# A change to a kernel

A Trainium2 kernel in raw Bass. Each change is traced through the code before it is run; then its result is given, and at the end why.

## The inputs

From the reference program:

~~~python
D_MODEL = 2048
BATCH = 1
SEQ = 256
DEPTH = 1
N_MIXERS = 3
GRID_W = 64
BRANCH_W = D_MODEL
NORM_EPS = 1e-6
POOL_WINDOWS = (2, 4, 8, 16)
N_POOL_GROUPS = 4
POOL_GROUP_DIM = BRANCH_W // N_POOL_GROUPS
GLA_HEADS = 4
GLA_KEY_W = D_MODEL // 2
GLA_VAL_W = BRANCH_W
GLA_DK = GLA_KEY_W // GLA_HEADS
GLA_DV = GLA_VAL_W // GLA_HEADS
GLA_LOWRANK = 16
GLA_TAU = 16.0
GLA_CHUNK = 64
ATTN_HEAD_DIM = 128
ATTN_HEADS = BRANCH_W // ATTN_HEAD_DIM
ATTN_KV_HEADS = 4
ATTN_GROUP = ATTN_HEADS // ATTN_KV_HEADS
ATTN_Q_W = ATTN_HEADS * ATTN_HEAD_DIM
ATTN_KV_W = ATTN_KV_HEADS * ATTN_HEAD_DIM
ATTN_BLOCK = 128
ROPE_AXIS_DIM = ATTN_HEAD_DIM // 2
ROPE_THETA = 10000.0
DEPTH_2 = 2
CHUNK = 64
N_MIXERS_2 = 2
EPS = 1e-6
A_HEADS = 16
A_HEAD_DIM = 128
A_INNER = A_HEADS * A_HEAD_DIM
CONV_K = 4
B_HEADS = 16
B_HEAD_DIM = 128
B_INNER = B_HEADS * B_HEAD_DIM
LEFT_CHUNKS = 8
BAND = (LEFT_CHUNKS + 1) * CHUNK
REL_CLIP = 256
_drawn_inputs = setup_inputs
def setup_inputs(seed=0):
    out = dict(first_inputs(seed))
    for name, value in second_inputs(seed + 1).items():
        if name != "x":
            out[name + "_2"] = value
    return out
def setup_inputs(seed=0):
    import zlib
    import numpy as np
    out = dict(_drawn_inputs(seed))
    spreads = {}
    factors = {'b_mod': 3.402,
     'norm_w_2': 3.201,
     'a_out_norm_w_2': 5.351,
     'b_q_norm_w_2': 8.0,
     'b_k_norm_w_2': 8.0}
    for name, (base, spread) in spreads.items():
        noise = np.random.default_rng([zlib.crc32(name.encode()), seed]).standard_normal(out[name].shape)
        drawn = base * np.exp(spread * noise) if base else spread * noise
        out[name] = __import__('jax').numpy.asarray(drawn.astype(out[name].dtype))
    for name, factor in factors.items():
        out[name] = (out[name] * factor).astype(out[name].dtype)
    return out
~~~

## The kernel

This version passes the check below. Parts that the changes do not touch are left out, as marked.

~~~python
from contextlib import ExitStack
import numpy as np
import concourse.bass as bass
from concourse import mybir
F32 = mybir.dt.float32
F32R = mybir.dt.float32r
ACT = mybir.ActivationFunctionType
ALU = mybir.AluOpType
P = 128
D = 2048
T = 256
KT = D // P
GC = 512
GM = GC // P
SLAB_K = 2
SLABS = KT // SLAB_K
RAW_SLOTS = 4
# ... lines 18 to 24 left out
PAD = 8
# ... lines 26 to 29 left out
REACH = T // 2 + PAD
PAIRS = BATCH * (T + P)
GATES = 2 * KT
G_GRP, G_WOUT, G_A, G_AOUT, G_B, G_BOUT, G_END = 0, 4, 8, 24, 28, 44, 48
# ... lines 34 to 40 stand in the diff
O_H = KT
O_Z = O_H + 4
O_A = O_Z + KT
O_AO = O_A + 4
# ... lines 45 to 50 left out
class Num:
    def __init__(self, c, var=None, mul=0):
        self.c, self.var, self.mul = c, var, mul
    def __add__(self, k):
        return Num(self.c + k, self.var, self.mul)
    def times(self, k):
        return Num(self.c * k, self.var, self.mul * k)
    @property
    def v(self):
        return self.c if self.var is None or self.mul == 0 else self.var * self.mul + self.c
class Own:
    def __init__(self, main):
        self.main, self.count, self.steps, self.loop_of = main, {}, [], None
    def also(self, sem):
        self.count[sem.name] = self.count.get(sem.name, Num(0)) + 1
        return sem
    def up(self, sem):
        self.also(sem)
        self.steps.append((sem, self.count[sem.name]))
        return sem
    def last(self, k=1):
        sem, n = self.steps[-k]
        return sem, n.v
    def reset(self):
        self.steps = [(self.main, self.count[self.main.name])]
    def enter(self, i, per):
        for s, k in per.items():
            self.count[s.name] = Num(self.count.get(s.name, Num(0)).c, i, k)
        self.loop_of = (dict(self.count), per)
        self.reset()
    def leave(self, times):
        was, per = self.loop_of
        rose = {n: self.count[n].c - was.get(n, Num(0)).c for n in self.count}
        told = {s.name: k for s, k in per.items()}
        assert {n: k for n, k in rose.items() if k} == told, (rose, told)
        for n in self.count:
            self.count[n] = Num(was[n].c + was[n].mul * times)
        self.reset()
# ... lines 89 to 108 stand in the diff
        top = [nc.sbuf_base + (-nc.sbuf_base) % 64]
        def at(name, shape, dtype, offset=None):
            size = int(np.prod(shape[1:])) * 4
            if offset is None:
                offset = top[0]
                top[0] += size + (-size) % 32
            return nc.alloc_sbuf_tensor_at(name, shape, dtype, offset=offset)
        def sem(name):
            return ctx.enter_context(nc.semaphore(name))
        raw = at("raw", [P, RAW_SLOTS, SLAB_K * GC], F32)
        w_hi_at = top[0]
        w_hi = at("w_hi", [P, HL_SLOTS, SLAB_K * GC], F32R)
        w_lo_at = top[0]
        w_lo = at("w_lo", [P, HL_SLOTS, SLAB_K * GC], F32R)
        a_at = top[0]
        a_hi = at("a_hi", [P, KT, T], F32R)
# ... lines 125 to 132 left out
        t0_at = top[0]
        t0 = at("t0", [P, 8 * REACH], F32)
        t1 = at("t1", [P, 4 * T], F32)
        t2 = at("t2", [P, 4 * T], F32)
# ... lines 137 to 154 left out
        row_max = at("row_max", [P, 2, BATCH], F32)
        row_sum = at("row_sum", [P, 2, BATCH], F32)
        conv_now = at("conv_now", [P, GM * 4], F32)
        assert top[0] <= nc.sbuf_usable_end, top[0]
# ... lines 159 to 167 stand in the diff
        dec_t = at("dec_t", [P, PAIRS], F32, a_at + 8192)
        gu_t = at("gu_t", [P, PAIRS], F32, a_at + 14336)
        l_t = at("l_t", [P, PAIRS], F32, a_at + 20480)
        a_t = at("a_t", [P, PAIRS], F32, a_at + 26624)
# ... lines 172 to 188 left out
        v_n = at("v_n", [P, 2, GC], F32, vo_at + 8 * PAIRS)
        acc = ctx.enter_context(nc.psum_tensor("acc", [P, 2, 4 * T], F32))
        misc = ctx.enter_context(nc.psum_tensor("misc", [P, 2048], F32))
        ident = consts[:, C_ID:C_ID + P]
        ones = consts[:, C_ONE:C_ONE + P]
# ... lines 194 to 202 left out
        s_raw = [sem(f"s_raw{i}") for i in range(RAW_SLOTS)]
        s_hi = sem("s_hi")
        s_lo = sem("s_lo")
        s_gate = sem("s_gate")
        s_used = sem("s_used")
        s_free = sem("s_free")
        s_opnd = sem("s_opnd")
        s_tmp = sem("s_tmp")
        s_rnd = sem("s_rnd")
# ... lines 212 to 218 stand in the diff
        s_u_sum = sem("s_u_sum")
        s_utok = sem("s_utok")
        s_window = sem("s_window")
        s_pool = sem("s_pool")
# ... lines 223 to 228 left out
        s_silu_c = sem("s_silu_c")
        s_sq = sem("s_sq")
        s_sums = sem("s_sums")
# ... lines 232 to 299 left out
        s_pv = sem("s_pv")
        s_zb = sem("s_zb")
        s_y = sem("s_y")
# ... lines 303 to 309 stand in the diff
                    sp.wait_ge(s_mod_used, mod_before(i) + 1)
                elif i >= 28:
                    sp.wait_ge(s_pool, 2 if i == 28 else 4)
                slot = MOD_SLOT[i]
                to = mod_ring[:, slot] if slot < MOD_SLOTS else mod_late[:, slot - MOD_SLOTS]
                sp.dma_start(to, mod_w[i]).then_inc(s_mod[slot], 16)
            def u_piece(kt, half):
                slot = 2 * (kt % 4) + half
                if kt >= 4:
                    sp.wait_ge(s_u_used[half], kt - 3)
                row = (2 * kt + half) * P
                sp.dma_start(u_ring[:, slot], weights[row:row + P, :]).then_inc(s_u[slot], 16)
# ... lines 322 to 341 stand in the diff
                if kt < 4:
# ... lines 343 to 372 stand in the diff
            for k, tile in enumerate((inv, inv_t)):
                for half in range(2):
                    for b in range(4):
                        at_ = (half * 4 + b) * HEADS
                        dst = inv_d[k][32 * b:32 * b + 32, half].rearrange("s h t -> h s t")
# ... lines 378 to 384 stand in the diff
                sp.dma_start(out_d[:, 4 * j:4 * j + 4], vo[:, 4 * j:4 * j + 4]).then_inc(s_outs[j], 16)
            for j in range(4):
                sp.wait_ge(s_outs[j], 16)
        @block.gpsimd
        def _(pool):
            pool.dma_start(consts[:], consts_d).then_inc(s_con, 16)
            pool.memset(small[:, 0:1], EPS).then_inc(s_eps, 1)
# ... lines 392 to 397 stand in the diff
            up_tile = up[:, 0:P].unsqueeze(1).to_broadcast([P, BATCH, P])
            pool.wait_ge(s_ab_dve, 6)
            for i in range(4):
# ... lines 401 to 438 left out
            def dense(out, compact):
                o = out[:, 0:8 * P].rearrange("p (n b t) -> p n b t", n=8, b=4)
                c = compact[:].rearrange("p (n t) -> p n t", n=8).unsqueeze(2).to_broadcast([P, 8, 4, 32])
                pool.tensor_tensor(o, c, block_mask.unsqueeze(1).to_broadcast([P, 8, 4, 32]), ALU.mult
# ... lines 443 to 449 left out
            def off_diagonal(col):
                mask = consts[:, col:col + P].unsqueeze(1).to_broadcast([P, BATCH, P])
                for half in range(2):
                    src = (l_x[:, 0:BATCH * T].rearrange("p (h t) -> p h t", h=BATCH)[:, :, 0:P] if half == 0 else
                           l_x[:, BATCH * T:PAIRS].rearrange("p (h t) -> p h t", h=BATCH))
                    out = t2[:, half * BATCH * P:(half + 1) * BATCH * P].rearrange("p (h t) -> p h t", h=BATCH)
                    pool.tensor_tensor(out, src, mask, ALU.mult).then_inc(s_dense, 1)
            for j in range(4):
# ... lines 458 to 462 left out
                if j == 0:
# ... lines 464 to 466 left out
                    dense(t1, xc)
# ... lines 468 to 481 left out
                if j < 3:
# ... lines 483 to 485 left out
                    dense(t1, xc)
# ... lines 487 to 499 left out
        def _(pe):
# ... lines 501 to 510 left out
            def by_token(out, kt, end, wh, wl, xh, xl):
                for half in range(2):
                    to, t = out[:, half * GC:(half + 1) * GC], slice(half * P, (half + 1) * P)
# ... lines 514 to 517 left out
            def group(free, n0, par, slot0, hi, lo, kt0=0, slabs=SLABS, ready=None,
                      fillers=None, products=by_channel):
                if free is not None:
                    pe.wait_ge(s_free, free.v)
                for s in range(slabs):
                    slot = (slot0 + s) % HL_SLOTS
                    pe.wait_ge(s_lo, (n0 + (s + 1)).v)
                    for kk in range(SLAB_K):
                        kt = s * SLAB_K + kk
                        if ready and (kt == 0 or ready(kt) != ready(kt - 1)):
                            pe.wait_ge(s_opnd, ready(kt))
                        row = slice(kk * GC, (kk + 1) * GC)
                        last = products(acc[:, par], kt, kt == slabs * SLAB_K - 1, w_hi[:, slot, row],
                                        w_lo[:, slot, row], hi[:, kt0 + kt], lo[:, kt0 + kt])
# ... lines 532 to 534 left out
            def partition_sums(src, out, first=True, last=True):
                for k in range(4):
                    ins = nc.tensor.matmul(out, ones, src[:, k * T:(k + 1) * T],
                                           start=first and k == 0, stop=last and k == 3)
                if last:
                    ins.then_inc(s_stat, 1)
            def bank(b):
                return acc[:, b // 2, b % 2 * GC:(b % 2 + 1) * GC] if b < 4 else misc[:, (b - 4) * GC:(b - 3) * GC]
            def pair_of_banks(j):
                return acc[:, j] if j < 2 else misc[:, (j - 2) * 2 * GC:(j - 1) * 2 * GC]
            def u_part(kt, j):
                for half in range(2):
                    last = nc.tensor.matmul(bank(2 * j + half), vo[:, kt, half * P:(half + 1) * P],
                                            u_ring[:, 2 * (kt % 4) + j // 2, j % 2 * GC:(j % 2 + 1) * GC],
# ... lines 549 to 557 left out
            def row_sums():
                pe.wait_ge(s_sums, 1)
                for half in range(2):
                    for k in range(4):
                        at_ = 2 * GC + T + half
                        nc.tensor.matmul(misc[:, at_:at_ + 1], t0[:, k * T + half * P:k * T + (half + 1) * P],
                                         ones[:, 0:1], start=k == 0, stop=k == 3)
                partition_sums(t0, misc[:, 2 * GC:2 * GC + T])
            def pool_windows(j):
# ... lines 567 to 570 left out
                for m in range(GM):
                    ch = slice(m * P, (m + 1) * P)
                    nc.tensor.matmul(out[:, m * T:m * T + REACH], u_tok[:, j, 0, ch], window[:, j, 0],
                                     start=m % 2 == 0, stop=False, skip_group_check=True)
                    last = nc.tensor.matmul(out[:, (m + 1) * T - REACH:(m + 1) * T], u_tok[:, j, 1, ch],
# ... lines 576 to 586 stand in the diff
                u_part(kt, 2)
            row_sums()
            u_first(4)
            pe.wait_ge(s_root, 1)
# ... lines 591 to 613 left out
            def g_half(part, j):
                if part == 0:
                    pe.wait_ge(s_pooled, j + 1)
                for s in range(HALF_SLABS):
                    n = (part * 4 + j) * HALF_SLABS + s
                    slot = n % HL_SLOTS
                    pe.wait_ge(s_lo, n + 1)
                    for kk in range(SLAB_K):
                        kt = part * KT // 2 + s * SLAB_K + kk
                        if j == 0:
                            pe.wait_ge(s_opnd, kt + 1)
                        row = slice(kk * GC, (kk + 1) * GC)
                        last = by_channel(pair_of_banks(j), kt, kt == KT - 1, w_hi[:, slot, row], w_lo[:, slot, row],
                                          a_hi[:, kt], a_lo[:, kt])
# ... lines 628 to 636 left out
            def early_sums():
                pe.wait_ge(s_sums, 4)
                partition_sums(t3, misc[:, 0:T], last=False)
                pe.wait_ge(s_sums, 5)
                partition_sums(t4, misc[:, 512:512 + T], last=False)
            for j in range(4):
                g = Num(G_WOUT + j)
                group(g + (-1), slab_of(g), j % 2, N_WOUT % HL_SLOTS, a_hi, a_lo,
                      ready=lambda kt: O_H + kt // 4 + 1, fillers={6: early_sums} if j == 3 else None)
            def last_sums():
# ... lines 647 to 649 left out
                partition_sums(t1, misc[:, 512:512 + T], first=False)
            def operand_b(kt):
                return O_Z + kt + 1
            def pairs(lhs, rhs, done, also=None):
                for h in range(BATCH):
                    k = h * T
                    nc.tensor.matmul(misc[:, k:k + T], lhs(h, 0), rhs(h, 0, T), start=True, stop=also is None)
# ... lines 657 to 661 left out
            def head_sums(n, src, at_=0):
                pe.wait_ge(s_sq2, n.v)
                for h in range(BATCH):
                    last = nc.tensor.matmul(misc[:, at_ + h * T:at_ + (h + 1) * T], ones, src[:, h * T:(h + 1) * T],
# ... lines 666 to 790 left out
            def early_sums_b():
                pe.wait_ge(s_sums, 7)
                partition_sums(t3, misc[:, 0:T], last=False)
            for j in range(4):
                g = Num(G_AOUT + j)
                group(g + (-1), slab_of(g), j % 2, 0, a_hi, a_lo, ready=lambda kt: O_A + kt // 4 + 1,
                      fillers={0: {0: lambda: head_sums(Num(12), t4, 1024)}, 3: {6: early_sums_b}}.get(j))
# ... lines 798 to 806 left out
            def turn(c, i, mul):
                return Num(c + 3 * mul) if i is None else Num(c, i, mul)
            def scores(i):
                pe.wait_ge(s_bn, turn(2, i, 2).v)
                for h in range(BATCH):
                    k = h * T
                    nc.tensor.matmul(misc[:, k:k + T], t2[:, k + P:k + T], t0[:, k:k + T], start=True, stop=True)
                    at_ = BATCH * T + h * P
                    last = nc.tensor.matmul(misc[:, at_:at_ + P], t2[:, k:k + P], t0[:, k:k + P],
# ... lines 816 to 836 left out
            def key_value_gate(i):
                g = Num(G_B + 1, i, 4) if i is not None else Num(G_B + 13)
# ... lines 839 to 854 left out
            for j in range(4):
                g = Num(G_BOUT + j)
                group(g + (-1), slab_of(g), j % 2, 0, a_hi, a_lo, ready=lambda kt: O_B + kt // 4 + 1)
        def wide(t, k0=0):
            return t[:, k0:k0 + 4].rearrange("p k t -> p (k t)")
# ... lines 860 to 862 left out
        def _(act):
            own = Own(s_hi)
            def hi_parts(n, count):
                for k in range(count):
# ... lines 867 to 873 stand in the diff
                        act.wait_ge(s_used, (m + (1 - HL_SLOTS)).v)
                    nc.scalar.activation(w_hi[:, m.c % HL_SLOTS], raw[:, q.c % RAW_SLOTS],
                                                 ACT.Copy).then_inc(own.up(s_hi), 1)
            def round_tiles(out, src, ready, bias=None):
                act.wait_ge(s_tmp, ready)
                if bias is None:
                    ins = nc.scalar.activation(out, src, ACT.Copy)
                else:
                    ins = nc.scalar.activation(out, src, ACT.Identity, bias=bias)
                ins.then_inc(own.up(s_rnd), 1)
# ... lines 884 to 889 left out
            def modulated(kt):
                act.wait_ge(s_mod_used, scale_at(kt) + 1)
                if kt % 4 == 0:
                    act.wait_ge(s_x[kt // 4], 16)
                nc.scalar.activation(vo[:, kt], xres[:, kt], ACT.Copy, scale=modv[:, KT + kt:KT + kt + 1]
                                     ).then_inc(own.up(s_hu), 1)
            def squares(j):
# ... lines 897 to 899 left out
                nc.scalar.activation((t0, t1, t2, t1)[j][:, 0:4 * T], wide(xres, 4 * j), ACT.Square
                                     ).then_inc(own.up(s_sq), 1)
            def operand_a(kt):
                round_tiles(a_hi[:, kt], tiles(t2)[:, kt % 4], kt + 1, bias=modv[:, kt:kt + 1])
            def u_by_token(j):
                act.wait_ge(s_u_sum, j + 1)
                for half in range(2):
                    src = acc[:, j] if j < 2 else misc[:, (j - 2) * 2 * GC:(j - 1) * 2 * GC]
                    nc.scalar.activation(u_tok[:, j, half], src[:, half * GC:(half + 1) * GC], ACT.Copy,
                                         scale=roots[:, T + half:T + half + 1]
                                         ).then_inc(own.up(s_utok if half else s_act), 1)
            def pooled_hi(j):
                act.wait_ge(s_pool, j + 1)
                if j % 2 == 0:
                    act.wait_ge(s_mod_used, shift_at(8 if j == 0 else 11) + 1)
                src = acc[:, j] if j < 2 else misc[:, (j - 2) * 2 * GC:(j - 1) * 2 * GC]
                nc.scalar.activation(wide(b_hi, 4 * j), src, ACT.Copy).then_inc(own.up(s_pool_hi), 1)
            def gate_g(j):
# ... lines 918 to 925 stand in the diff
                squares(kt)
            modulated(4)
            act.wait_ge(s_stat, 1)
            rsqrt(roots[:], misc[:, 2 * GC:2 * GC + T + 2], s_root, scale=1.0 / D)
            modulated(5)
# ... lines 931 to 956 stand in the diff
            pooled_hi(3)
            for kt in range(12, KT):
                operand_a(kt)
                hi_parts(Num(kt - 4), 1)
            hi_parts(Num(12), 15)
            for j in range(4):
# ... lines 963 to 969 stand in the diff
                if j == 2:
                    act.wait_ge(s_ab, 16)
                    nc.scalar.activation(ab_hi[:], ab_raw[:], ACT.Copy).then_inc(own.up(s_ab_hi), 1)
# ... lines 973 to 977 left out
                if j >= 2:
                    act.wait_ge(s_sums, 2 * j - 1)
                plain, weighed = (t3, t4) if j == 0 else (t0, t1)
                nc.scalar.activation(plain[:, 0:4 * T], wide(xres, 4 * j), ACT.Square).then_inc(own.up(s_sq), 1)
# ... lines 982 to 986 left out
                if j == 3:
                    hi_parts(n, 3)
                    act.wait_ge(s_stat, 2)
                    rsqrt(r1, misc[:, 0:T], s_root, scale=1.0 / D)
                    act.wait_ge(s_var2, 1)
                    rsqrt(r2[:], r2[:], s_root, scale=1.0 / D)
                hi_parts(n + 3 if j == 3 else n, 5 if j == 3 else SLABS)
# ... lines 994 to 1009 left out
            def norm_inputs(g):
                act.wait_ge(s_taps, (g + (1 - G_A)).v)
                nc.scalar.activation(t1[:, 0:4 * T], t0[:, 0:4 * T], ACT.Silu).then_inc(own.up(s_act), 1)
                act.wait_ge(*own.last())
                nc.scalar.activation(t2[:, 0:4 * T], t1[:, 0:4 * T], ACT.Square).then_inc(own.up(s_sq2), 1)
            with act.Fori(0, 4) as i:
                own.enter(i, {s_tap: 8, s_act: 4, s_sq2: 2, s_rinv: 2, s_e: 1, s_hi: 16})
                for k, power in ((0, log_q), (1, 0.0)):
# ... lines 1018 to 1020 left out
                    hi_parts(n, 2)
                    norm_inputs(g)
                    hi_parts(n + 2, 2)
                    act.wait_ge(s_nrm, Num(1 + k, i, 2).v)
                    rsqrt(t3[:], misc[:, 0:1024], s_rinv, power=power)
                    hi_parts(n + 4, 3)
# ... lines 1027 to 1029 left out
                    hi_parts(n + 7, 1)
                own.leave(4)
            def solve_copies(j, step):
                out = {0: (t3[:], misc[:, 0:1024]),
# ... lines 1034 to 1037 left out
                       7: (wide(vo, BATCH * j), misc[:, 0:1024])}
                if step == 2:
                    act.wait_ge(s_solve_pe, 8 * j + 3)
                    nc.scalar.activation(t3[:], misc[:, 0:1024], ACT.Copy).then_inc(own.up(s_solve_act), 1)
                    nc.scalar.activation(wide(vo, BATCH * j), misc[:, 1024:2048], ACT.Copy
                        ).then_inc(own.up(s_solve_act), 1)
                elif step in out:
                    act.wait_ge(s_solve_pe, 8 * j + step + 1)
                    nc.scalar.activation(*out[step], ACT.Copy).then_inc(own.up(s_solve_act), 1)
            for g in range(G_A + 8, G_AOUT):
# ... lines 1048 to 1052 left out
                else:
                    nc.scalar.activation(t4[:], wide(vo, BATCH * j), ACT.Square).then_inc(own.up(s_sq2), 1)
                for k in range(8):
# ... lines 1056 to 1065 left out
                    if j >= 0 and k == (2 if last else 6):
                        act.wait_ge(s_zr, j + 1)
                        nc.scalar.activation(t4[:], t4[:], ACT.Silu).then_inc(own.up(s_zs), 1)
                    if j >= 0 and k == (3 if last else 7):
                        round_tiles(wide(a_hi, 4 * j), wide(vo, 4 * j), T_A + 1 + j)
                    hi_parts(n + k, 1)
                if g >= G_A + 11 and g < G_AOUT - 1:
                    solve_copies(j + 1, 7)
            nc.scalar.activation(ones_r[:], ones, ACT.Copy).then_inc(own.up(s_ones), 1)
            for j in range(4):
# ... lines 1076 to 1079 left out
                if j >= 2:
                    act.wait_ge(s_sums, 4 + j)
                nc.scalar.activation((t3 if j == 0 else t0)[:, 0:4 * T], wide(xres, 4 * j), ACT.Square
                    ).then_inc(own.up(s_sq), 1)
                n = slab_of(Num(G_AOUT + j)) + AHEAD
                if j == 3:
                    hi_parts(n, 3)
                    act.wait_ge(s_stat, 4)
                    rsqrt(r1, misc[:, 0:T], s_root, scale=1.0 / D)
                    hi_parts(n + 3, 3)
                    act.wait_ge(s_rt, 1)
                    nc.scalar.activation(r_tok[:], misc[:, 512:514], ACT.Copy).then_inc(own.up(s_rtok), 1)
                    hi_parts(n + 6, 2)
                else:
                    hi_parts(n, SLABS)
            with act.Fori(0, 4) as i:
                own.enter(i, {s_act: 10, s_sq2: 2, s_sqh: 2, s_rinv: 2, s_vn: 1, s_prob: 1, s_ptc_act: 1, s_zb: 1,
                              s_rnd: 1, s_hi: 32})
                for k, power in ((0, log_q), (1, 0.0)):
# ... lines 1099 to 1105 left out
                    nc.scalar.activation(t1[:, 0:4 * T], t0[:, 0:4 * T], ACT.Square).then_inc(own.up(s_sq2), 1)
                    act.wait_ge(*own.last())
                    nc.scalar.activation(sq_hi[:], t1[:, 0:4 * T], ACT.Copy).then_inc(own.up(s_sqh), 1)
                    hi_parts(n, 4)
                    act.wait_ge(s_nrm, Num(13 + k, i, 2).v)
                    rsqrt(t3[:], misc[:, 0:1024], s_rinv, scale=1.0 / P, power=power)
                    hi_parts(n + 4, 4)
# ... lines 1113 to 1116 left out
                for half in range(2):
                    nc.scalar.activation(v_n[:, half], acc[:, 0, half * GC:(half + 1) * GC], ACT.Copy,
                                         scale=r_tok[:, half:half + 1]).then_inc(own.up(s_vn if half else s_act), 1)
                hi_parts(n, 2)
# ... lines 1121 to 1129 left out
                hi_parts(n + 2, 4)
# ... lines 1131 to 1133 left out
                hi_parts(n + 6, 2)
                g = g + 1
                act.wait_ge(s_zbr, Num(1, i, 1).v)
                nc.scalar.activation(t1[:, 0:4 * T], t1[:, 0:4 * T], ACT.Silu).then_inc(own.up(s_zb), 1)
                hi_parts(slab_of(g) + AHEAD, 2)
                act.wait_ge(s_tmp, Num(T_B + 1, i, 1).v)
                nc.scalar.activation(a_hi[:, bass.ds(i * 4, 4)].rearrange("p k t -> p (k t)"),
                                             t1[:, 0:4 * T], ACT.Copy).then_inc(own.up(s_rnd), 1)
                hi_parts(slab_of(g) + (AHEAD + 2), 6)
                own.leave(4)
            for j in range(4):
                hi_parts(slab_of(Num(G_BOUT + j)) + AHEAD, SLABS)
        @block.vector
        def _(dve):
            own = Own(s_lo)
            def summed(tile, weight, col, start, out, done):
                nc.vector.tensor_tensor_reduce(out=tile, in0=tile, in1=weight, scale=1.0, scalar=start,
# ... lines 1151 to 1170 stand in the diff
                            dve.wait_ge(s_u_used[m.c % 2], KT - 3 + m.c // 2)
                        else:
                            dve.wait_ge(s_u_sum, 2 if m.c % 2 == 0 else 4)
                    dve.wait_ge(s_hi, (m + 1).v)
# ... lines 1175 to 1182 stand in the diff
                    ins = nc.vector.tensor_tensor(out_lo, src, hi.bitcast(F32), ALU.subtract)
                else:
                    ins = nc.vector.scalar_tensor_tensor(out=out_lo, in0=src, scalar=bias, in1=hi.bitcast(F32),
                                                         op0=ALU.add, op1=ALU.subtract)
                ins.then_inc(own.up(s_opnd), 1)
# ... lines 1188 to 1194 left out
            def scaled(out, src, scalar, row, done=None):
                nc.vector.scalar_tensor_tensor(out=out, in0=src, scalar=scalar, in1=row,
                                                       op0=ALU.mult, op1=ALU.mult
                                                           ).then_inc(own.up(done or s_dve), 1)
            def mod_column(i, col):
# ... lines 1200 to 1202 left out
                summed(tile, silu_b[:], col, vecs[:, V_BMOD + col:V_BMOD + col + 1], modv[:, col:col + 1], s_mod_used)
            def scale_column(kt):
                mod_column(scale_at(kt), KT + kt)
            def shift_column(kt):
                mod_column(shift_at(kt), kt)
            def normed(kt):
                if kt == 0:
                    dve.wait_ge(s_root, 1)
                scaled(tiles(t2)[:, kt % 4], xres[:, kt], modv[:, KT + kt:KT + kt + 1], r1, s_tmp)
            def operand_a(kt):
                dve.wait_ge(s_mod_used, shift_at(kt) + 1)
                lo_tiles(a_lo[:, kt], tiles(t2)[:, kt % 4], a_hi[:, kt], kt + 1, bias=modv[:, kt:kt + 1])
            def pooled_lo(j):
                dve.wait_ge(s_pool_hi, j + 1)
                src = acc[:, j] if j < 2 else misc[:, (j - 2) * 2 * GC:(j - 1) * 2 * GC]
                nc.vector.tensor_tensor(wide(b_lo, 4 * j), src, wide(b_hi, 4 * j).bitcast(F32), ALU.subtract
                                        ).then_inc(own.up(s_pooled), 1)
            def add_squares(j):
# ... lines 1221 to 1223 left out
                add(t0[:, 0:4 * T], t0[:, 0:4 * T], (t0, t1, t2, t1)[j][:, 0:4 * T], done=s_sums if j == 3 else None)
# ... lines 1225 to 1227 left out
            dve.wait_ge(s_silu_c, 1)
            dve.wait_ge(*own.last())
            for kt in range(3):
                scale_column(kt)
            add_squares(1)
            scale_column(3)
# ... lines 1234 to 1264 stand in the diff
            operand_a(11)
            lo_parts(Num(6), 2)
            for j in range(1, 4):
                pooled_lo(j)
            for kt in range(12, KT):
                shift_column(kt)
                normed(kt)
                lo_parts(Num(kt - 4), 1)
                operand_a(kt)
# ... lines 1274 to 1280 stand in the diff
                    scaled(tiles(z)[:, m], acc[:, j % 2, m * T:(m + 1) * T],
                           vecs[:, V_PSC + 4 * j + m:V_PSC + 4 * j + m + 1], vo[:, 4 * j + m],
                           done=s_tmp if m == 3 else None)
                lo_tiles(wide(a_lo, 4 * j), z[:, 0:4 * T], wide(a_hi, 4 * j), O_H + 1 + j)
                dve.sem_inc(own.also(s_free), 1)
                lo_parts(Num(N_GRP + 9 + 2 * j), 2)
            lo_parts(Num(N_WOUT + 9), 6)
            for j in range(4):
                dve.wait_ge(s_used, slab_of(Num(G_WOUT + j + 1)).c)
                dve.wait_ge(*own.last())
                dve.wait_ge(s_gate, 8 * (j + 1))
# ... lines 1292 to 1300 left out
                if j in (1, 2):
                    dve.wait_ge(s_sq, 4 + 5 * j + 1)
                    add(t3[:], t3[:], t0[:, 0:4 * T], done=s_sums)
                    dve.wait_ge(s_sq, 4 + 5 * j + 5)
                    add(t4[:], t4[:], t1[:, 0:4 * T], done=s_sums)
                n = slab_of(Num(G_WOUT + j)) + AHEAD
                if j == 3:
                    lo_parts(n, 3)
# ... lines 1309 to 1320 left out
                lo_parts(n + 3 if j == 3 else n, 5 if j == 3 else SLABS)
# ... lines 1322 to 1326 left out
            dtb = vecs[:, V_DTB:V_DTB + HEADS].unsqueeze(1).to_broadcast([P, 2, HEADS])
# ... lines 1328 to 1340 left out
            nc.vector.scalar_tensor_tensor(
                out=decay[:].rearrange("p (a h) -> p a h", a=2), in0=halves[0], scalar=-1.0,
                in1=ab_t[:, 4, 0:HEADS].unsqueeze(1).to_broadcast([P, 2, HEADS]), op0=ALU.mult, op1=ALU.mult
                    ).then_inc(own.up(s_ab_dve), 1)
            def by_root(out, par, root, done):
                ins = nc.vector.tensor_tensor(tiles(out), tiles(acc[:, par]),
                                              root.unsqueeze(1).to_broadcast([P, GM, T]), ALU.mult)
                ins.then_inc(own.up(done), 1)
                dve.wait_ge(*own.last())
                dve.sem_inc(own.also(s_free), 1)
            def other_taps(g, par, to, src):
# ... lines 1352 to 1358 left out
                for d in range(1, 4):
                    for m in range(GM):
# ... lines 1361 to 1363 left out
                        ins = nc.vector.scalar_tensor_tensor(out=out, in0=src[:, m * T:(m + 1) * T - d],
                                                             scalar=conv_now[:, 4 * m + 3 - d:4 * m + 4 - d],
                                                             in1=out, op0=ALU.mult, op1=ALU.add)
                        ins.then_inc(own.up(s_taps if (d, m) == (3, GM - 1) else s_dve), 1)
# ... lines 1368 to 1397 left out
            def invert(s):
                below = 31 - s
                tmp = prod[:, 0:below * (s + 1)].rearrange("p (t c) -> p t c", t=below)
                row = inv[:, s, 0:s + 1].unsqueeze(1).to_broadcast([P, below, s + 1])
# ... lines 1402 to 1478 left out
            with dve.Fori(0, 4) as i:
                own.enter(i, {s_free: 4, s_qs: 2, s_zbr: 1, s_sql: 2, s_bn: 2, s_biased: 1, s_max: 1, s_pn: 1, s_ptc_dve: 1, s_tmp: 1,
                              s_opnd: 1, s_dve: 6, s_lo: 32})
                for k, (out, w) in enumerate(((t2, V_QNW), (t0, V_KNW))):
# ... lines 1483 to 1487 left out
                    nc.vector.tensor_tensor(sq_lo[:], t1[:, 0:4 * T], sq_hi[:].bitcast(F32), ALU.subtract
                                            ).then_inc(own.up(s_sql), 1)
                    lo_parts(n, 5)
                    dve.wait_ge(s_rinv, Num(13 + k, i, 2).v)
                    scaled(out[:, 0:4 * T], t0[:, 0:4 * T], vecs[:, w:w + 1], t3[:], done=s_bn)
                    lo_parts(n + 5, 2)
# ... lines 1494 to 1508 left out
                    lo_parts(n + 7, 1)
# ... lines 1510 to 1512 left out
                lo_parts(n, 3)
# ... lines 1514 to 1516 left out
                for half, at_, w in halves_of_pairs():
                    p = by_head(p_t, at_, w)
                    add(p, p, row_sum[:, half].unsqueeze(2).to_broadcast([P, BATCH, w]), ALU.mult,
                        done=None if half else s_pn)
                lo_parts(n + 3, 3)
# ... lines 1522 to 1524 left out
                lo_parts(n + 6, 2)
                n = n + SLABS
                dve.wait_ge(s_used, slab_of(Num(G_B + 4, i, 4)).v)
                by_root(t1, 1, r1, s_zbr)
                dve.wait_ge(s_zb, Num(1, i, 1).v)
                dve.wait_ge(s_pv, Num(1, i, 1).v)
                add(t1[:, 0:4 * T], t1[:, 0:4 * T], misc[:, 0:4 * T], ALU.mult, done=s_tmp)
                lo_parts(n, 2)
                dve.wait_ge(s_rnd, Num(O_B + 1, i, 1).v)
                nc.vector.tensor_tensor(
                    a_lo[:, bass.ds(i * 4, 4)].rearrange("p k t -> p (k t)"), t1[:, 0:4 * T],
                    a_hi[:, bass.ds(i * 4, 4)].rearrange("p k t -> p (k t)").bitcast(F32), ALU.subtract
                        ).then_inc(own.up(s_opnd), 1)
                lo_parts(n + 2, 6)
                own.leave(4)
            for j in range(4):
                dve.wait_ge(s_used, slab_of(Num(G_BOUT + j + 1)).c)
                add(wide(vo, 4 * j), acc[:, j % 2], wide(xres, 4 * j), done=s_y)
                dve.sem_inc(own.also(s_free), 1)
                lo_parts(slab_of(Num(G_BOUT + j)) + AHEAD, SLABS)
def slabs(m, groups):
    k = m.shape[0]
    cols = np.stack([m[:, c:c + GC] for c in groups])
    s = cols.reshape(len(groups), k // (SLAB_K * P), SLAB_K, P, GC).transpose(0, 1, 3, 2, 4)
    return s.reshape(-1, P, SLAB_K * GC)
def channels(v):
    return v.reshape(-1, P).T
def build_stream(i):
    w_in = i["pool_w_in"][0]
    u = w_in[:, :D].reshape(U_PIECES // 2, P, 2, D // 2).transpose(0, 2, 1, 3).reshape(U_PIECES, P, D // 2)
    g = slabs(w_in, [D + GC * j for j in range(4)]).reshape(4, 2, HALF_SLABS, P, SLAB_K * GC)
    g = g.transpose(1, 0, 2, 3, 4).reshape(-1, P, SLAB_K * GC)
    gate = i["w_mod"][0][:, 2 * D:].T.reshape(KT, P, 2, D // 2).transpose(0, 2, 1, 3).reshape(GATES, P, D // 2)
    grp = np.concatenate([slabs(i["pool_w_grp"][0, j], [0]) for j in range(4)])
    quarters = [GC * j for j in range(4)]
    a = i["a_w_in_2"][0]
    order_a = [c for j in range(4) for c in (GC * j, D + GC * j)]
    order_a += [2 * D + GC * j for j in range(4)] + [3 * D + GC * j for j in range(4)]
    order_b = [k * D + GC * j for j in range(4) for k in range(4)]
# ... lines 1564 to 1571 stand in the diff
    return np.stack([blocks[which, k] for _, which, k in order])
def build_window():
    w = np.zeros((4, T, T), np.float32)
    for j, width in enumerate(WINDOWS):
# ... lines 1576 to 1579 left out
    return np.stack([w[:, :P, :REACH], w[:, P:, T - REACH:]], axis=1).transpose(2, 0, 1, 3)
def build_vecs(i, order_a):
    conv = i["a_conv_w_2"][0]
    conv = np.stack([conv[:, c + P * m:c + P * (m + 1)] for c in order_a[:12] for m in range(GM)])
    rows = [i["a_a_log_2"][0], i["a_dt_bias_2"][0]]
    return np.concatenate([
        channels(i["b_mod"][0]), channels(i["pool_scale"][0]), channels(i["final_norm_g"]),
        channels(i["norm_w_2"][0]), channels(i["norm_w_2"][1]), conv.transpose(2, 0, 1).reshape(P, -1),
        i["a_out_norm_w_2"].T, i["b_q_norm_w_2"].T, i["b_k_norm_w_2"].T,
        *[np.broadcast_to(r, (P, r.size)) for r in rows]], axis=1)
def build_consts():
    r, c = np.arange(P)[:, None], np.arange(P)[None, :]
    one = np.ones((P, P))
    half, quarter = c // 64 == r // 64, c // 32 == r // 32
    return np.concatenate([r == c, r > c, one, r <= c, one, quarter, half & ~quarter, ~half],
                          axis=1).astype(np.float32)
def kernel(**inputs):
    import concourse.bacc as bacc
    from concourse.bass_utils import run_bass_kernel_spmd
    i = {k: np.asarray(v) for k, v in inputs.items()}
    stream, order_a = build_stream(i)
    rel = i["b_rel_bias_2"][0]
    arrays = {
        "weights": stream,
        "mod_w": build_mod(i),
        "x_t": i["x"][0].T.reshape(KT, P, T).transpose(1, 0, 2),
        "c": i["c"],
        "vecs": build_vecs(i, order_a),
        "consts": build_consts(),
        "window": build_window(),
        "w_ab": i["a_w_in_2"][0][:, 4 * D:].reshape(KT, P, 2 * HEADS).transpose(1, 0, 2),
        "bias": rel[:, ::-1],
    }
    arrays = {k: np.ascontiguousarray(v) for k, v in arrays.items()}
# ... lines 1614 to 1618 left out
    return r.results[0]["out"].transpose(2, 1, 0).reshape(1, T, D)
~~~

## The check

Each version is built for the chip and then run in the instruction-level simulator with its race detector on. The run must end, and the outputs must be finite and agree with the reference within bounds. A version can fail by a data race, a semaphore race, a deadlock, NaN or inf, wrong values, a read of memory that it has not written, or a refusal by the build. The simulator fills memory that was never written with NaN and refuses most reads of bytes that still belong to an earlier tile. The race detector takes semaphore waits and drains, with what follows from them, as order. Queue order serves between TensorE's matmuls and transposes, except in the row-tile case below; on another engine it does not order a compute instruction's write after an earlier compute instruction's read, whatever the distance. It also counts as data races, when nothing orders them, two engines on one PSUM bank and 32-partition quadrant, reads included; two matmuls from different row tiles of one tiling mode into one bank and quadrant; and two Pool instructions in which different Q7 cores both read or both write the same 16 partitions, the cores being counted from each operand's start partition. A wait on an engine's compute instruction covers its earlier compute instructions. Most reads of SBUF or PSUM bytes last written under another tensor's name are refused, padding included.

## Change 1, to the kernel above

~~~diff
--- before.py
+++ after.py
@@ -34,7 +34,7 @@
 GRP_SLABS = GM // SLAB_K
 HALF_SLABS = SLABS // 2
 N_GRP = 4 * SLABS
-N_GATE = 20
+N_GATE = 12
 U_PIECES = 2 * KT
 N_WOUT = N_GRP + 4 * GRP_SLABS
 N_SLABS = N_WOUT + (G_END - G_WOUT) * SLABS
@@ -89,20 +89,14 @@
 def slab_of(g):
     return g.times(SLABS) + (N_WOUT - G_WOUT * SLABS)
 def scale_at(kt):
-    return kt if kt < 5 else kt + 2 + max(0, (kt - 6) // 2)
+    return kt if kt < 5 else kt + 6 + (kt > 8) + (kt > 11)
 def shift_at(kt):
-    return 5 + kt if kt < 2 else 10 + 3 * (kt - 2) if kt < 6 else 16 + kt
+    return 5 + kt if kt < 6 else {6: 15, 7: 19}.get(kt, 16 + kt)
 MOD_SLOT = [i % 4 for i in range(26)] + [3, 1, 4, 5, 4, 5]
 def mod_use(i):
     return MOD_SLOT[:i].count(MOD_SLOT[i])
 def mod_before(i):
     return max(k for k in range(i) if MOD_SLOT[k] == MOD_SLOT[i])
-def gate_piece(k):
-    return N_GATE + 2 * k + 1
-def stream_of(n):
-    if n.var is not None or n.c >= N_GATE + GATES:
-        return n + GATES
-    return Num(n.c if n.c < N_GATE else 2 * n.c - N_GATE)
 def program(nc, weights, mod_w, x_t, c_d, vecs_d, consts_d, window_d, w_ab_d, bias_d, out_d):
     ctx = ExitStack()
     with ctx:
@@ -159,9 +153,10 @@
         mod_ring = at("mod_ring", [P, MOD_SLOTS, D], F32, b_at)
         mod_late = at("mod_late", [P, 2, D], F32, vo_at)
         u_ring = at("u_ring", [P, U_SLOTS, D // 2], F32, w_lo_at)
-        c_row = at("c_row", [1, D], F32, w_hi_at)
+        c_all = at("c_all", [P, D], F32, w_hi_at)
         silu_b = at("silu_b", [P, D], F32, t34_at)
         window = at("window", [P, 4, 2, REACH], F32, t0_at)
+        gate_ring = [at("gate0", [P, D // 2], F32, t0_at), at("gate1", [P, D // 2], F32, t0_at + 32 * REACH)]
         u_tok = at("u_tok", [P, 4, 2, GC], F32, vo_at)
         q_n = at("q_n", [P, 4 * T], F32, a_at)
         k_n = at("k_n", [P, 4 * T], F32, a_at + 4096)
@@ -212,7 +207,7 @@
         s_mod = [sem(f"s_mod{i}") for i in range(MOD_SLOTS + 2)]
         s_mod_used = sem("s_mod_used")
         s_c = sem("s_c")
-        s_c_all = sem("s_c_all")
+        s_gate_in = [sem("s_gate_in0"), sem("s_gate_in1")]
         s_u = [sem(f"s_u{i}") for i in range(U_SLOTS)]
         s_u_used = [sem("s_u_used0"), sem("s_u_used1")]
         s_hu = sem("s_hu")
@@ -303,7 +298,7 @@
         block = ctx.enter_context(nc.Block())
         @block.sync
         def _(sp):
-            sp.dma_start(c_row[:], c_d).then_inc(s_c, 16)
+            sp.dma_start(c_all[:], c_d.to_broadcast([P, D])).then_inc(s_c, 16)
             sp.dma_start(vecs[:], vecs_d).then_inc(s_vec, 16)
             def mod_block(i):
                 if 4 <= i < 28 or i >= 30:
@@ -322,20 +317,9 @@
             def land(q, slot):
                 sp.dma_start(raw[:, slot], weights[bass.ds((q + U_PIECES).times(P).v, P), :]
                              ).then_inc(s_raw[slot], 16)
-            def slot_free(q):
-                if q < RAW_SLOTS:
-                    return
-                before = q - RAW_SLOTS
-                if before < N_GATE:
-                    sp.wait_ge(s_lo, before + 1)
-                elif before >= N_GATE + 2 * GATES:
-                    sp.wait_ge(s_lo, before - GATES + 1)
-                elif (before - N_GATE) % 2:
-                    sp.wait_ge(s_gate, (before - N_GATE) // 2 + 1)
-                else:
-                    sp.wait_ge(s_lo, (before - N_GATE) // 2 + N_GATE + 1)
             def piece(q):
-                slot_free(q)
+                if q >= RAW_SLOTS:
+                    sp.wait_ge(s_lo, q - RAW_SLOTS + 1)
                 land(Num(q), q % RAW_SLOTS)
             for kt in range(KT):
                 mod_block(scale_at(kt))
@@ -343,30 +327,27 @@
                     sp.dma_start(xres[:, 4 * kt:4 * kt + 4], x_t[:, 4 * kt:4 * kt + 4]).then_inc(s_x[kt], 16)
                 u_piece(kt, 0)
                 if kt == 4:
-                    mod_block(shift_at(0))
-                    mod_block(shift_at(1))
+                    for k in range(6):
+                        mod_block(shift_at(k))
                 u_piece(kt, 1)
-                if kt in (7, 9, 11, 13):
-                    mod_block(shift_at((kt - 7) // 2 + 2))
+                if kt in (8, 11):
+                    mod_block(shift_at(6 if kt == 8 else 7))
                 if kt in (12, 14):
                     piece(kt - 12)
                     piece(kt - 11)
-            for kt in range(6, 12):
+            for kt in range(8, 12):
                 mod_block(shift_at(kt))
-                if kt in (7, 9):
-                    piece((kt - 7) // 2 + 4)
-            piece(6)
-            piece(7)
+                piece(kt - 4)
             for kt in range(12, KT):
                 mod_block(shift_at(kt))
                 piece(kt - 4)
-            for q in range(12, 56 + GATES):
+            for q in range(12, 56):
                 piece(q)
             def slabs_between(a, b):
                 with sp.Fori(a // 4, b // 4) as i:
                     for k in range(4):
                         sp.wait_ge(s_lo, Num(k - 3, i, 4).v)
-                        land(Num(GATES + k, i, 4), k)
+                        land(Num(k, i, 4), k)
             middle = slab_of(Num(G_A + 9)).c + AHEAD + SLABS + 1
             slabs_between(56, middle)
             sp.wait_ge(s_inv, 1)
@@ -378,7 +359,7 @@
                         sp.dma_start(dst, tile[at_:at_ + HEADS]).then_inc(s_invd, 16)
                     m = middle + 2 * k + half
                     sp.wait_ge(s_lo, m - RAW_SLOTS + 1)
-                    land(Num(GATES + m), m % RAW_SLOTS)
+                    land(Num(m), m % RAW_SLOTS)
             slabs_between(middle + 4, N_SLABS)
             for j in range(4):
                 sp.wait_ge(s_y, j + 1)
@@ -392,6 +373,15 @@
             pool.memset(small[:, 1:2], -0.5 * float(np.log(P))).then_inc(s_eps, 1)
             pool.wait_ge(s_stat, 1)
             pool.dma_start(window[:], window_d).then_inc(s_window, 16)
+            for k in range(GATES):
+                if k >= 2:
+                    pool.wait_ge(s_gate, k - 1)
+                elif k == 1:
+                    pool.wait_ge(s_sums, 1)
+                else:
+                    pool.wait_ge(s_pool, 4)
+                row = (U_PIECES + N_SLABS + k) * P
+                pool.dma_start(gate_ring[k % 2][:], weights[row:row + P, :]).then_inc(s_gate_in[k % 2], 16)
             pool.wait_ge(s_opnd, O_Z)
             pool.dma_start(ab_raw[:], w_ab_d.rearrange("p k c -> p (k c)")).then_inc(s_ab, 16)
             up = consts[:, C_UP:C_UP + T]
@@ -576,11 +566,6 @@
                                             window[:, j, 1], start=False, stop=m % 2 == 1, skip_group_check=True)
                 last.then_inc(s_pool, 1)
             pe.wait_ge(s_con, 16)
-            pe.wait_ge(s_c, 16)
-            for k in range(4):
-                ins = nc.tensor.matmul(misc[:, k * GC:(k + 1) * GC], ones[0:1, :], c_row[:, k * GC:(k + 1) * GC],
-                                       start=True, stop=True)
-            ins.then_inc(s_c_all, 1)
             for kt in range(4):
                 u_first(kt)
                 u_ready(kt, 1)
@@ -867,7 +852,7 @@
                     m = n + k
                     if m.var is None and m.c >= N_SLABS:
                         return
-                    q = stream_of(m)
+                    q = m
                     act.wait_ge(s_raw[q.c % RAW_SLOTS],
                                 Num(16 * (q.c // RAW_SLOTS + 1), q.var, 16 * q.mul // RAW_SLOTS).v)
                     if m.var is not None or m.c >= HL_SLOTS:
@@ -918,8 +903,8 @@
                 act.wait_ge(s_used, 4 * HALF_SLABS + HALF_SLABS * (j + 1))
                 src = acc[:, j] if j < 2 else misc[:, (j - 2) * 2 * GC:(j - 1) * 2 * GC]
                 nc.scalar.activation(wide(vo, 4 * j), src, ACT.Silu).then_inc(own.up(s_silu_g), 1)
-            act.wait_ge(s_c_all, 1)
-            nc.scalar.activation(silu_b[:], misc[:], ACT.Silu).then_inc(own.up(s_silu_c), 1)
+            act.wait_ge(s_c, 16)
+            nc.scalar.activation(silu_b[:], c_all[:], ACT.Silu).then_inc(own.up(s_silu_c), 1)
             act.wait_ge(s_eps, 2)
             for kt in range(4):
                 modulated(kt)
@@ -931,26 +916,33 @@
             operand_a(0)
             operand_a(1)
             modulated(6)
+            operand_a(2)
+            operand_a(3)
             modulated(7)
-            for kt in range(2, 6):
-                operand_a(kt)
-                modulated(2 * kt + 4)
-                modulated(2 * kt + 5)
-                if kt >= 4:
-                    hi_parts(Num(2 * kt - 8), 2)
+            operand_a(4)
+            operand_a(5)
+            modulated(8)
+            modulated(9)
             operand_a(6)
+            for kt in range(10, 13):
+                modulated(kt)
             operand_a(7)
+            modulated(13)
+            hi_parts(Num(0), 2)
+            modulated(14)
+            modulated(15)
+            hi_parts(Num(2), 2)
+            operand_a(8)
+            operand_a(9)
             u_by_token(0)
-            operand_a(8)
+            operand_a(10)
             u_by_token(1)
-            operand_a(9)
+            operand_a(11)
             u_by_token(2)
-            operand_a(10)
             hi_parts(Num(4), 1)
             pooled_hi(0)
-            operand_a(11)
+            u_by_token(3)
             hi_parts(Num(5), 1)
-            u_by_token(3)
             pooled_hi(1)
             hi_parts(Num(6), 2)
             pooled_hi(2)
@@ -963,7 +955,7 @@
                 gate_g(j)
                 hi_parts(Num(27 + 4 * j), 4 if j < 3 else 2)
             for j in range(4):
-                round_tiles(wide(a_hi, 4 * j), (t1, t2)[j % 2][:, 0:4 * T], O_H + 1 + j)
+                round_tiles(wide(a_hi, 4 * j), t2[:, 0:4 * T], O_H + 1 + j)
                 hi_parts(Num(N_GRP + 9 + 2 * j), 2)
             hi_parts(Num(N_WOUT + 9), 6)
             for j in range(4):
@@ -1151,20 +1143,20 @@
                                                op0=ALU.mult, op1=ALU.add, accum_out=out
                                                ).then_inc(own.up(done), 1)
             def add_gate(k):
-                q, kt = gate_piece(k), k // 2
-                dve.wait_ge(s_raw[q % RAW_SLOTS], 16 * (q // RAW_SLOTS + 1))
+                kt = k // 2
+                dve.wait_ge(s_gate_in[k % 2], 16 * (k // 2 + 1))
                 half, whole = gate_half[:, kt:kt + 1], modv[:, 2 * KT + kt:2 * KT + kt + 1]
                 base = vecs[:, V_BMOD + 2 * KT + kt:V_BMOD + 2 * KT + kt + 1]
                 if k % 2:
                     dve.wait_ge(s_gate, k)
-                summed(raw[:, q % RAW_SLOTS], silu_b[:, k % 2 * (D // 2):(k % 2 + 1) * (D // 2)], kt,
+                summed(gate_ring[k % 2][:], silu_b[:, k % 2 * (D // 2):(k % 2 + 1) * (D // 2)], kt,
                        half if k % 2 else base, whole if k % 2 else half, s_gate)
             def lo_parts(n, count):
                 for k in range(count):
                     m = n + k
                     if m.var is None and m.c >= N_SLABS:
                         return
-                    q = stream_of(m)
+                    q = m
                     slot = m.c % HL_SLOTS
                     if m.var is None and m.c < HL_SLOTS:
                         if m.c < HL_SLOTS - 2:
@@ -1175,8 +1167,8 @@
                     nc.vector.tensor_tensor(w_lo[:, slot], raw[:, q.c % RAW_SLOTS],
                                                     w_hi[:, slot].bitcast(F32), ALU.subtract
                                                         ).then_inc(own.up(s_lo), 1)
-                    if m.var is None and N_GATE <= m.c < N_GATE + GATES:
-                        add_gate(m.c - N_GATE)
+                    if m.var is None and N_GATE <= m.c < N_GATE + 2 * GATES and m.c % 2 == 0:
+                        add_gate((m.c - N_GATE) // 2)
             def lo_tiles(out_lo, src, hi, rounded, bias=None):
                 dve.wait_ge(s_rnd, rounded)
                 if bias is None:
@@ -1234,31 +1226,38 @@
             add_squares(2)
             add_squares(3)
             scale_column(4)
-            shift_column(0)
-            shift_column(1)
+            for kt in range(6):
+                shift_column(kt)
             scale_column(5)
             normed(0)
             normed(1)
             scale_column(6)
-            operand_a(0)
-            operand_a(1)
-            scale_column(7)
-            for kt in range(2, 6):
-                shift_column(kt)
-                normed(kt)
-                scale_column(2 * kt + 4)
+            for kt in range(4):
                 operand_a(kt)
-                scale_column(2 * kt + 5)
-            lo_parts(Num(0), 2)
+                normed(kt + 2)
+                if kt % 2:
+                    scale_column(7 + kt // 2)
+            operand_a(4)
+            operand_a(5)
             shift_column(6)
             normed(6)
-            lo_parts(Num(2), 2)
+            scale_column(9)
             operand_a(6)
+            scale_column(10)
+            scale_column(11)
             shift_column(7)
             normed(7)
-            for kt in range(8, 12):
+            scale_column(12)
+            operand_a(7)
+            for kt in range(13, KT):
+                scale_column(kt)
+            lo_parts(Num(0), 2)
+            shift_column(8)
+            normed(8)
+            lo_parts(Num(2), 2)
+            for kt in range(9, 12):
+                operand_a(kt - 1)
                 shift_column(kt)
-                operand_a(kt - 1)
                 normed(kt)
             pooled_lo(0)
             lo_parts(Num(4), 2)
@@ -1274,7 +1273,8 @@
             lo_parts(Num(12), N_GRP - 3)
             add(gains[:], vecs[:, V_FG:V_FG + KT], vecs[:, V_NW0:V_NW0 + KT], ALU.mult, done=s_gains)
             for j in range(4):
-                z = (t1, t2)[j % 2]
+                z = t2
+                dve.wait_ge(*own.last())
                 dve.wait_ge(s_silu_g, j + 1)
                 dve.wait_ge(s_used, N_GRP + GRP_SLABS * (j + 1))
                 for m in range(GM):
@@ -1564,8 +1564,7 @@
     rest = np.concatenate([g, grp, slabs(i["pool_w_out"][0], quarters), slabs(a, order_a),
                            slabs(i["a_w_out_2"][0], quarters), slabs(i["b_w_in_2"][0], order_b),
                            slabs(i["b_w_out_2"][0], quarters)])
-    mixed = np.stack([rest[N_GATE:N_GATE + GATES], gate], axis=1).reshape(-1, P, SLAB_K * GC)
-    return np.concatenate([u, rest[:N_GATE], mixed, rest[N_GATE + GATES:]]).reshape(-1, SLAB_K * GC), order_a
+    return np.concatenate([u, rest, gate]).reshape(-1, SLAB_K * GC), order_a
 def build_mod(i):
     blocks = i["w_mod"][0][:, :2 * D].T.reshape(2, KT, P, D)
     order = sorted([(scale_at(k), 1, k) for k in range(KT)] + [(shift_at(k), 0, k) for k in range(KT)])
~~~

### Trace

1. Hunks in order.
 - N_GATE goes from 20 to 12.
 - `scale_at` and `shift_at` are re-ordered. `gate_piece` and `stream_of` are removed.
 - `c_row` becomes `c_all` [P, D] at w_hi_at. `gate0` is placed at t0_at and `gate1` at t0_at + 32*REACH.
 - `s_c_all` is dropped; `s_gate_in` is added.
 - SP: c is loaded by broadcast, `slot_free` is simplified, and the piece and mod order changes.
 - Pool: 32 gate DMAs go into the two-deep ring.
 - PE: the broadcast matmuls of c into misc are removed.
 - ACT: silu reads `c_all`; the start order changes; the group rounding reads t2 only.
 - DVE: `add_gate` reads the ring, one gate per two slabs; the start order changes; z is always t2, with an added own wait.
 - Host: the gate rows go to the end of the stream.

2. Mod order. `scale_at` gives 0..4, 11, 12, 13, 14, 16, 17, 18, 20, 21, 22, 23. `shift_at` gives 5..10, 15, 19, 24..31. Together these are 0..31, each once. SP issues 0..4, then 5..10 at kt=4, 11..14, then 15 after scale 8, 16..18, 19 after scale 11, 20..23, 24..31. DVE consumes scale 4, shifts 0..5, scales 5..8, shift 6, scales 9..11, shift 7, scales 12..15, shift 8 and on, which is the same order. Closed.

3. t2 tiles at the start. Does `normed(4)` overwrite tile 0 while `operand_a(0)` still reads it? In the loop, kt=2 runs `operand_a(2)` first, which waits for s_rnd 3. That rounding waited for s_tmp 3, which is `normed(2)`, issued after DVE `operand_a(0)`. A wait on a compute instruction covers its engine's earlier compute instructions. `normed(5)` follows s_rnd 4, hence `normed(3)`, issued after `operand_a(1)`. `normed(6)` follows s_rnd 6, `normed(7)` and `normed(8)` likewise. Closed.

4. c. `s_c` reaches 16, then ACT reads `c_all`, 8192 bytes over the first two w_hi slots at 4096 each. `hi_parts(Num(0), 2)` rewrites them later, after `modulated` waits on s_mod_used, and DVE's columns follow `dve.wait_ge(s_silu_c, 1)`. The removed matmuls take `s_c_all` and its only wait with them. Closed.

5. Start order for a cycle. ACT `hi_parts(Num(0), 2)` needs pieces 0 and 1, landed at SP kt=12 behind u_piece(12, 0), which waits for s_u_used 9 and so for `modulated` up to 8, earlier on ACT. Pieces 2 and 3 come at kt=14 and need about u step 11. Piece 4 waits for s_lo 1, and DVE does `lo_parts(Num(0), 2)` before shift 8. mod 28 waits for s_pool 2. No cycle is seen in the printed lines.

6. Ring bytes. REACH = 128+8 = 136; t0 holds 8*136*4 = 4352 bytes, and 32*REACH = 4352, so gate1 coincides with t1. Each gate is 1024*4 = 4096 bytes. Gate 0 waits for s_pool 4, after the last window read. Gate 1 waits for s_sums 1, which `add_squares(3)`, the last reader of t1 squares, raises. Gate k >= 2 waits for s_gate k-1, the end of gate k-2. z no longer uses t1. Each ring half has its own DMA semaphore, waited at 16*(k//2+1). Closed up to the w_out groups.

7. When are gates consumed? GM=4, GRP_SLABS=2, SLABS=8, N_GRP=32, N_WOUT=40. Gate k sits behind slab m = 12+2k, so gate 31 is at m = 74. DVE runs `lo_parts(Num(12), N_GRP - 3)` = 12..40, then 41..48 in the group loop, then `lo_parts(Num(N_WOUT + 9), 6)` = 49..54. Gates 0..21 are done there. The next slab is 55 = 40 + AHEAD, so AHEAD is 15. Loop j=0 takes 55..62 (gates 22..25), j=1 takes 63..70 (26..29), j=2 takes 71..78 (30, 31). The old form ended at m = 20+31 = 51, before this loop.
 The waits `s_gate, 8 * (j + 1)` are met: 22 >= 8, 26 >= 16, 30 >= 24, 32 >= 32. Pool issues `ab_raw` after gate 31, whose DMA needs s_gate 30, met at m=70; ACT wants s_ab only at j=2. No deadlock there.

8. Do the operands of the late gates survive? `summed` reads `silu_b`, 8192 bytes at t34_at, exactly the size of two tiles of 4096. At j=0 ACT executes `plain, weighed = (t3, t4) if j == 0 else (t0, t1)` and `nc.scalar.activation(plain[:, 0:4 * T], wide(xres, 4 * j), ACT.Square)`. The declarations of t3 and t4 are left out; the offset's name and the exact size place silu_b on that pair. Formerly every gate had been read by then.
 Now gate 22 comes at m=56 in j=0. DVE waits there for s_hi 57; hi 55..62 stand after the squares on ACT, so the wait covers the square write. Gate 22 then reads the first half of silu_b, `k % 2 * (D // 2)` = 0, over bytes last written as t3. This is ordered, so it is no race at that point, but the tensor's name is wrong: the check refuses the read. Without the refusal, the gates from 22 on would be computed from squares.

9. The same for the ring. Gate 26's DMA into t0 is issued once s_gate is 25, reached at m=60 in j=0. At j=1 ACT writes squares into t0 and t1, and DVE reads t0 after s_sq 10 (4 + 5 + 1), before `lo_parts` reaches m=64 where gate 26 is consumed. No printed line orders ACT's write against the DMA of gate 26 or 27. This is a data race, one group later than step 8. A hidden ACT wait for DVE's read of gate 26 could not be met, since that read needs hi 64, which follows on ACT.

10. Stream rows. The host writes u, rest, gate; Pool reads row (32 + N_SLABS + k)*P, and `land` takes n + U_PIECES. The z change: `dve.wait_ge(*own.last())` and the s_rnd wait in `lo_tiles` order t2's reuse. Both close.

11. Weighing. The spread of 32 gates to m=74 outlives the storage of silu_b (step 8) and of the ring (step 9). Step 8 comes first, at j=0 with gate 22, on every schedule. It rests on t3 and t4 lying at t34_at. The race of step 9 follows at j=1 and rests on printed lines alone. The forecast is a refused read of bytes that now belong to t3, with the data race as second candidate.

Verdict before the run: it reads memory that it has not written, or goes out of bounds (chance of passing: 4 in 100).

### Result

The version read memory that it had not written, or went out of bounds.

~~~text
RuntimeError: Attempt to read data for sbuf tensor silu_b_84 (id: 41) accessed memory that's potentially conflicting with
  - t3_61 (line 109, 
~~~

## Trying a fix

Step 8 of the trace found this fault. The message, cut after its first conflicting tensor, refuses a read of silu_b_84 against t3_61, likely gate 22 at m = 56, after the j = 0 squares. Gates must end by slab 54; one per slab ends at 43, which also removes the ring race of step 9.

~~~diff
--- before.py
+++ after.py
@@ -1168,6 +1168,6 @@
                                                     w_hi[:, slot].bitcast(F32), ALU.subtract
                                                         ).then_inc(own.up(s_lo), 1)
-                    if m.var is None and N_GATE <= m.c < N_GATE + 2 * GATES and m.c % 2 == 0:
-                        add_gate((m.c - N_GATE) // 2)
+                    if m.var is None and N_GATE <= m.c < N_GATE + GATES:
+                        add_gate(m.c - N_GATE)
             def lo_tiles(out_lo, src, hi, rounded, bias=None):
                 dve.wait_ge(s_rnd, rounded)
~~~

Gates 0..31 now follow slabs 12..43. ACT's hi part 54 needs a landing that waits for s_lo 51, so the squares into t3, t4 and later t0, t1 follow every gate read. Pool needs only earlier s_gate counts, so no cycle appears, and s_gate keeps its total of 32. The remaining risk is a second fault in the new start order or in left-out users of t0 or t1 that the refusal hid. Chance of passing: 83 in 100.

The patched version passed the check.

The pass confirms that gates one per slab, the last behind slab 43, remove the refused read; the version was not run on a chip. The race of step 9 was never shown by a run. The patch cures the fault and gives up the spacing of two slabs per gate. The forecast's "Pool needs only earlier s_gate counts" is false: gates 0 and 1 wait by `pool.wait_ge(s_pool, 4)` and `pool.wait_ge(s_sums, 1)`.

## Why change 1 failed

The deciding rule is the check's own: most reads of SBUF or PSUM bytes last written under another tensor's name are refused, and DVE's read of `silu_b` is one of them. Before the change, `N_GATE = 20` and one gate per slab put gate 31 behind slab 51, inside the 55 slabs, 0 to 54, that precede the w_out loop. After it gate 31 stood behind slab 74, inside that loop.

A chip would be harmed too (not run): by the code, the even gates from 22 on would be summed with squares in place of the first half of silu(c). For the odd gates this leans on the left-out line that writes `weighed`.

The trace in hindsight. The forecast was right, and step 8 decided it with the count of step 7. Step 11 says too much where it lets the race of step 9 rest on printed lines alone: most ACT lines around the squares, among them the one that writes `weighed`, are left out. AHEAD = 15 in step 7 was inferred from the next slab, since its line is left out. The place of t3 and t4 at `t34_at` in step 8 was inferred as well; the message confirms that t3 overlaps `silu_b`. The race of step 9, ACT's squares into t0 and t1 against the DMAs of gates 26 and 27, is not shown by any run and leans on left-out ACT waits. The patched version does not have it, because gate 31 is consumed behind slab 43. The pass also bears out, in the simulator, the start order of steps 2 to 5 and the ring waits of step 6.

To carry over. When work tied to a slab counter is spread more thinly, compute the slab of its last piece and compare it with the first later write to every buffer that the work still reads, resident operands as well as the ring. Then find the wait that puts that write after the last read, since the slab numbers alone do not order two engines.
